# Two-layer encoder with differential, dilated and cross attention plus convolutional FFN

A Trainium2 kernel in Tile, and a series of changes to it. Each change is traced through the code, then its result is given.

The kernel runs a two-layer encoder on 512 rows of width 1024: differential self-attention in layer 0, dilated self-attention in layer 1, and in both a cross attention over 256 memory rows and a convolution-gated FFN. Weights lie in `wall` as units of 128 by 1024 values, which `fetch` reads strictly in stream order, mostly through `expect`, `pump` and `unit`, and `evac` splits into a high and a low part in tags `whi` and `wlo`; `mm3` adds three products of these parts in PSUM. The tensor queue keeps the order of the code through `manual_schedule`, and `weave` places the next projection's matmuls between attention steps, while the other engines' work is ordered by priority, with waits and slot releases generated from each tile's accesses. `OutNorm` does the output projection, residual and layer norm per block of 128 rows, stores the result to a DRAM tile `y{ln}`, and transposes it for the next stage through delayed `turn` calls; the last one stores to `out` and has no `turn`.

## The kernel

This version passes the check below.

~~~python
from contextlib import ExitStack
import numpy as np
import concourse.bass as bass
import concourse.tile as tile
from concourse import mybir
from concourse._compat import with_exitstack
F32 = mybir.dt.float32
F32R = mybir.dt.float32r
BF16 = mybir.dt.bfloat16
AF = mybir.ActivationFunctionType
ALU = mybir.AluOpType
AX = mybir.AxisListType
D = 1024
SEQ = 512
MEM = 256
FF = 2816
NJ = FF // 128
DH = 8
LH = 16
XH = 4
ALPHA = 4.0 ** 0.25
EPS = 1e-5
NEG = -1e30
LOOK = 4
LEAD = 0.05
LEADF = 0.4
LEADX = 0.35
NORM = 7000
V1_AT = 2
LATER = -30
TURN0, TURNS, VALUES = 0.2, 0.2, 0.95
LAG = 2
UB = 3
URGENT = 400
WARM = 8
PUMP = (0, 1, 2, 4)
def _perm(a):
    return a
def _unperm(a):
    return a
def _kt(a):
    k, n = a.shape
    return a.reshape(k // 128, 128, n).transpose(1, 0, 2).reshape(128, -1)
def _n_unit(w, u, half):
    return _kt(w[u * 256:(u + 1) * 256, half * 512:(half + 1) * 512])
def _nat_units(w):
    return [_n_unit(w, u, half) for half in range(2) for u in range(w.shape[0] // 256)]
def _out_units(w):
    nu = w.shape[0] // 256
    return [_n_unit(w, u, half) for u, half in _out_order(nu)]
def _out_order(nu):
    if nu > 4:
        return [(u, half) for u in range(nu) for half in range(2)]
    return [(0, 0), (1, 0), (0, 1), (1, 1), (2, 0), (2, 1), (3, 0), (3, 1)]
def _t_unit(w, c0):
    return _kt(w[:, c0:c0 + 128])
def _wall(i):
    u = []
    def cross(l):
        wq, wkv, wo = i["xatt_w_q"][l], i["xatt_w_kv"][l], i["xatt_w_o"][l]
        memT = i["mem"][0].T
        a = [_kt(memT[h * 512:(h + 1) * 512]) for h in range(2)]
        b = [_t_unit(wkv, m * 128) for m in range(8)]
        b += _nat_units(wkv[:, D:])
        b += [_t_unit(wq, m * 128) for m in range(8)]
        return a, b + _out_units(wo)
    def ffn(l):
        wi, wo = i["ffn_w_in"][l], i["ffn_w_out"][l]
        a = []
        for j in range(NJ):
            a += [_t_unit(wi, j * 128), _t_unit(wi, FF + j * 128)]
        return a + _out_units(wo)
    xT = _perm(i["x"][0]).T
    w = i["diff_w_qkv"][0]
    vu = _nat_units(w[:, 2 * D:])
    for n in range(4):
        u += [_kt(xT[n * 256:(n + 1) * 256]), vu[n]]
    for h in range(DH):
        u += [_t_unit(w, h * 128), _t_unit(w, D + h * 128)]
        if h == V1_AT:
            u += vu[4:]
    a, b = cross(0)
    o = _out_units(i["diff_w_o"][0])
    u += o + a + b + ffn(0)
    w = i["dil_w_qkv"][0]
    def qk(p):
        return [_t_unit(w, (3 * g + s) * D + p * 128) for g in range(3) for s in range(2)]
    for p in range(LH // 2):
        u += qk(p)
        if p % 2 == 0:
            cols = [((3 * g + 2) * D + (p + j) * 128, 128) for j in range(2) for g in (1, 2)]
            v = np.concatenate([w[:, c:c + n] for c, n in cols], axis=1)
            u += [_kt(v[n * 256:(n + 1) * 256]) for n in range(4)]
            v = w[:, 2 * D + p * 128:2 * D + (p + 2) * 128]
            u += [_kt(v[n * 512:(n + 1) * 512]) for n in range(2)]
    a, b = cross(1)
    o = _out_units(i["dil_w_o"][0])
    u += o + a + b + ffn(1)
    return np.concatenate([np.ascontiguousarray(a).ravel() for a in u])
def _tables():
    p, j = np.arange(128)[:, None], np.arange(896)[None]
    full = -np.abs(p + 384 - j)
    k = np.arange(256)[None]
    inner = np.abs(64 + p - k)
    last = np.where((p < 64) & (k >= 128), np.abs(p + 192 - k), 9999)
    edge = np.where((p >= 64) & (k < 128), np.abs(p - 64 - k), last)
    near = [np.where(d <= 64, -d, NEG) for d in (inner, edge)]
    d = np.abs(p - np.arange(128)[None])
    far = [np.where(d <= 64, -4 * d, NEG), np.where(d % 4 == 0, -4 * d, NEG)]
    dil = np.concatenate(near + far, axis=1)
    return full.astype(np.float32), dil.astype(np.float32), np.eye(128, dtype=np.float32)
@with_exitstack
def encoder(ctx: ExitStack, tc: tile.TileContext, wall, xin, lam, subln, conv, lngb, tabf, tabd, eye, out):
    nc = tc.nc
    PS = bass.MemoryType.PSUM
    const = ctx.enter_context(tc.tile_pool(name="const", bufs=1))
    acts = ctx.enter_context(tc.tile_pool(name="acts", bufs=2))
    wp = ctx.enter_context(tc.tile_pool(name="wp", bufs=6))
    st = ctx.enter_context(tc.tile_pool(name="st", bufs=4))
    dram = ctx.enter_context(tc.tile_pool(name="dram", bufs=1, space=bass.MemoryType.DRAM))
    pa = ctx.enter_context(tc.tile_pool(name="pa", bufs=2, space=PS))
    ctx.enter_context(tc.manual_schedule(engines={mybir.EngineType.PE}))
    ident = const.tile([128, 128], F32, name="ident")
    mhalf = const.tile([128, 4], F32, name="mhalf")
    nc.vector.memset(mhalf, -0.5)
    nc.scalar.copy(mhalf, mhalf)
    warm = wp.tile([128, 1024], BF16, tag="wlo", name="warm")[:, :512]
    nc.vector.memset(warm, 0.0)
    ps = pa.tile([128, 512], F32, tag="a", name="ps_a")
    for n in range(WARM):
        nc.tensor.matmul(ps, warm[:, :128], warm, start=True, stop=True)
    state = {"off": 0, "n": 0}
    plan, queue = [], []
    look = {"n": LOOK}
    def fetch(n, parts=1, eng=nc.sync):
        raw = wp.tile([128, 1024], F32, tag="raw", name=f"raw{state['n']}", bufs=4)
        o = state["off"]
        src = wall[o:o + 128 * n].rearrange("(p n) -> p n", n=n)
        for c in range(parts):
            f = sl(c, n // parts)
            state["dma"] = eng.dma_start(raw[:, f], src[:, f])
        state["off"] = o + 128 * n
        state["n"] += 1
        return raw
    def halves():
        hi = wp.tile([128, 1024], F32R, tag="whi", name=f"whi{state['n']}")
        lo = wp.tile([128, 1024], F32R, tag="wlo", name=f"wlo{state['n']}")
        return hi, lo
    def split(n):
        raw = fetch(n)
        hi, lo = halves()
        with tc.high_priority(offset=LATER):
            evac(raw[:, :n], hi[:, :n], lo[:, :n])
        return hi, lo
    def expect(*items):
        plan.extend(items)
    def pump(k):
        while plan and len(queue) < k:
            if callable(plan[0]):
                if not plan[0]():
                    break
                plan.pop(0)
            else:
                queue.append(split(plan.pop(0)))
    def unit():
        pump(1 + look["n"])
        return queue.pop(0)
    def evac(ps, hi, lo, scale=None):
        if scale is None:
            nc.scalar.copy(hi, ps)
            nc.vector.tensor_tensor(lo, ps, hi.bitcast(F32), op=ALU.subtract)
        else:
            nc.scalar.mul(hi, ps, scale)
            nc.vector.scalar_tensor_tensor(lo, ps, scale, hi.bitcast(F32), op0=ALU.mult, op1=ALU.subtract)
    pe = {"now": 0.0}
    due = []
    def tick(dt):
        pe["now"] += dt
        while due and due[0][0] <= pe["now"]:
            due.pop(0)[1]()
    def flush():
        while due:
            due.pop(0)[1]()
    def mm3(ps, ah, al, bh, bl, start, stop):
        nc.tensor.matmul(ps, ah, bh, start=start, stop=False)
        nc.tensor.matmul(ps, ah, bl, start=False, stop=False)
        nc.tensor.matmul(ps, al, bh, start=False, stop=stop)
        n = 1
        for d in ps.shape[1:]:
            n *= d
        tick(max(3 * 216 * n // 512, 324))
    def bank(pool, tag):
        return pool.tile([128, 512], F32, tag=tag, name="ps_" + tag)
    def sl(k, n=128):
        return slice(k * n, k * n + n)
    def t_proj(ps, act, n=SEQ):
        xh, xl = act
        wh, wl = unit()
        for k in range(8):
            mm3(ps[:, :n], wh[:, sl(k)], wl[:, sl(k)], xh[:, k, :n], xl[:, k, :n], k == 0, k == 7)
            yield 3 * 216 * n // 512
    class Halves:
        def __init__(self, pss, act):
            self.pss, self.act = pss, act
            self.us = [unit() for _ in pss]
            self.half(0)
        def half(self, hf):
            xh, xl = self.act
            t = sl(hf, 256)
            for (wh, wl), ps in zip(self.us, self.pss):
                for k in range(8):
                    mm3(ps[:, t], wh[:, sl(k)], wl[:, sl(k)], xh[:, k, t], xl[:, k, t], k == 0, k == 7)
    def run(gen):
        for _ in gen:
            pass
    def take(gen, t):
        while t > 0:
            d = next(gen, None)
            if d is None:
                break
            t -= d
    def weave(main, fills, lead):
        cur, spent = 0, 0.0
        for pos in main:
            while cur < min(int(pos), len(fills)):
                run(fills[cur][0])
                cur, spent = cur + 1, 0.0
            while cur < len(fills):
                gen, total = fills[cur][:2]
                goal = (pos + (fills[cur] + (lead,))[2] - cur) * total
                d = 0
                while spent < goal and d is not None:
                    d = next(gen, None)
                    spent += d or 0
                if d is not None:
                    break
                cur, spent = cur + 1, 0.0
        for fill in fills[cur:]:
            run(fill[0])
    def new_act(name):
        h = acts.tile([128, 8, 512], F32R, tag="ah", name=name + "h")
        l = acts.tile([128, 8, 512], F32R, tag="al", name=name + "l")
        return h, l
    def places(where):
        if not callable(where):
            return lambda n: bank(*where)
        two = []
        def at(n):
            if not two:
                two.extend(where())
            return two[n]
        return at
    class OutNorm:
        def __init__(self, ln, nk, ktile):
            self.ln, self.nk, self.ktile = ln, nk, ktile
            self.acc, self.us, self.done = {}, {}, set()
            self.order = _out_order(nk // 2)
        def part(self, u, q, hf):
            wh, wl = self.us[u, hf]
            for j in range(2):
                k = 2 * u + j
                ah, al = self.ktile(k)
                t, w = sl(q), sl(j, 512)
                mm3(self.acc[q][hf], ah[:, t], al[:, t], wh[:, w], wl[:, w], k == 0, k == self.nk - 1)
                yield 648
            self.done.add((u, q, hf))
        def load(self, u, hf):
            while (u, hf) not in self.us:
                self.us[self.order.pop(0)] = unit()
        def early(self, q, banks):
            self.acc[q] = banks()
            for u, hf in _out_order(4)[:6]:
                self.load(u, hf)
                yield from self.part(u, q, hf)
        def finish(self, banks, first, res, last, turns, lead_in, rows=None):
            ln, nu = self.ln, self.nk // 2
            with ExitStack() as c:
                if rows is None:
                    tp = c.enter_context(tc.tile_pool(name=f"tail{ln}", bufs=1, reuse_waits="tile"))
                    rows = lambda n, dt=F32: tp.tile([128, D], dt, name=f"row{n}")
                gb = [rows(n) for n in range(2)]
                for n in range(2):
                    nc.scalar.dma_start(gb[n], bass.AP(lngb.tensor, lngb.offset + (ln * 2 + n) * D,
                                                       [[0, 128], [1, D]]))
                xs = [rows(2 + q) for q in range(4)]
                tmp, sq = rows(6), rows(7, BF16)
                for q in range(4):
                    nc.scalar.dma_start(xs[q], res[sl(q), :])
                ynext, act = None, None
                if not last:
                    ynext = dram.tile([SEQ, D], F32, name=f"y{ln}")
                    act = new_act(f"x{ln}")
                def left(u, q, hf):
                    if (u, q, hf) not in self.done:
                        run(self.part(u, q, hf))
                look["n"] = 0
                for us, qs in first:
                    for u in us:
                        self.load(*u)
                    for q in qs:
                        if q not in self.acc:
                            self.acc[q] = banks(q)
                    for u in us:
                        for q in qs:
                            left(u[0], q, u[1])
                ready = 0.0
                for q in range(4):
                    for n, hf in ((q, 0), (1, 0), (q, 1)) if q == 0 else ((q, 0), (q, 1)):
                        for u in range(nu):
                            self.load(u, hf)
                            left(u, n, hf)
                    self.norm(q, xs[q], gb, out if last else ynext, tmp, sq)
                    pump(PUMP[q])
                    if not last:
                        ready = max(ready, pe["now"]) + NORM
                        for n in range(2):
                            due.append((ready + 700 * n,
                                        lambda q=q, n=n, x=xs[q], where=places(turns(q)):
                                        self.turn(q, n, x, act, where(n))))
                look["n"] = LOOK
                led = lead_in(act)
                flush()
                return act, ynext, led
        def norm(self, q, xs, gb, dst, tmp, sq):
            sm = st.tile([128, 6], F32, name="sm6", tag="sm6")
            for hf in range(2):
                f = sl(hf, 512)
                nc.vector.scalar_tensor_tensor(xs[:, f], xs[:, f], ALPHA, self.acc[q][hf],
                                               op0=ALU.mult, op1=ALU.add, accum_out=sm[:, hf:hf + 1])
            nmu, ss, ve, rs = (sm[:, n:n + 1] for n in range(2, 6))
            nc.vector.tensor_scalar(nmu, sm[:, 0:1], sm[:, 1:2], -1.0 / D, op0=ALU.add, op1=ALU.mult)
            nc.scalar.activation(sq, xs, AF.Square, bias=nmu, accum_out=ss)
            for n in range(2):
                f = sl(n, 512)
                nc.vector.scalar_tensor_tensor(tmp[:, f], xs[:, f], nmu, gb[0][:, f], op0=ALU.add, op1=ALU.mult)
            nc.vector.tensor_scalar(ve, ss, 1.0 / D, EPS, op0=ALU.mult, op1=ALU.add)
            nc.gpsimd.tensor_tensor(rs, ve, mhalf[:, 0:1], op=ALU.pow)
            for n in range(2):
                f = sl(n, 512)
                nc.vector.scalar_tensor_tensor(xs[:, f], tmp[:, f], rs, gb[1][:, f], op0=ALU.mult, op1=ALU.add)
                nc.scalar.dma_start(dst[sl(q), f], xs[:, f])
        def turn(self, q, n, xs, act, ps):
            tps = ps.rearrange("p (a b) -> p a b", b=128)
            for k in range(4):
                nc.tensor.transpose(tps[:, k, :], xs[:, sl(n * 4 + k)], ident)
            pe["now"] += 440
            d = (slice(None), sl(n, 4), sl(q))
            with tc.high_priority(offset=URGENT):
                evac(tps, act[0][d], act[1][d])
    def mem_load(mt):
        if mt is None:
            return False
        for n in range(2):
            raw = fetch(1024)
            f = sl(n, 4)
            evac(raw, mt[0][:, f, :].rearrange("p a b -> p (a b)"), mt[1][:, f, :].rearrange("p a b -> p (a b)"))
        return True
    def mem_keys(mt, kv, ms):
        for m in ms:
            ps = bank(pa, "a")
            run(t_proj(ps, mt, MEM))
            with tc.high_priority(offset=URGENT):
                evac(ps[:, :MEM], kv[0][:, m, :], kv[1][:, m, :])
    def mem_values(mt, kv, pz):
        mh, ml = mt
        for hf in range(2):
            pss = [bank(pz, "o") for q in range(2)]
            for u in range(4):
                wh, wl = unit()
                for q in range(2):
                    for j in range(2):
                        k = 2 * u + j
                        w = sl(j, 512)
                        mm3(pss[q], mh[:, k, sl(q)], ml[:, k, sl(q)], wh[:, w], wl[:, w], k == 0, k == 7)
            for q in range(2):
                evac(pss[q], kv[2][:, q, sl(hf, 512)], kv[3][:, q, sl(hf, 512)])
    def stack_q(ps, q0, q1, s0, s1):
        a, b = slice(0, 64), slice(64, 128)
        nc.scalar.mul(q0[a, :], ps[a, :], s0)
        nc.scalar.mul(q1[b, :], ps[b, :], s1)
        nc.vector.scalar_tensor_tensor(q0[b, :], ps[a, :], s0, q0[a, :].bitcast(F32), op0=ALU.mult, op1=ALU.subtract)
        nc.vector.scalar_tensor_tensor(q1[a, :], ps[b, :], s1, q1[b, :].bitcast(F32), op0=ALU.mult, op1=ALU.subtract)
    def stack_k(ps, k0, k1, kl):
        a, b = slice(0, 64), slice(64, 128)
        nc.scalar.copy(k0[a, :], ps[a, :])
        nc.scalar.copy(k1[b, :], ps[b, :])
        nc.vector.tensor_tensor(kl[a, :], ps[a, :], k0[a, :].bitcast(F32), op=ALU.subtract)
        nc.vector.tensor_tensor(kl[b, :], ps[b, :], k1[b, :].bitcast(F32), op=ALU.subtract)
        nc.scalar.copy(k0[b, :], ps[a, :])
        nc.scalar.copy(k1[a, :], ps[b, :])
    def stacked_scores(Ss, t, qs, ks, kl):
        for c, S in enumerate(Ss):
            nc.tensor.matmul(S, qs[c][:, t], ks[c], start=True, stop=False)
        for c, S in enumerate(Ss):
            h = sl(c, 64)
            nc.tensor.matmul(S, qs[c][h, t], kl[h, :], start=False, stop=True)
    def diff_attention(act, oT, pz, vp, ap, on_):
        V = vp.tile([128, 4, D], F32, name="V")
        tab = vp.tile([128, 896], F32, name="tabf")
        sub = vp.tile([128, 128], F32, name="sub")
        lm = vp.tile([128, 4, 64], F32, name="lm")
        lp = vp.tile([128, 2, 64], F32, name="lp")
        ls = vp.tile([128, 4], F32, name="ls")
        nlam = vp.tile([128, 1], F32, name="nlam")
        def vproj0():
            pss = [bank(pa, "a") if q < 2 else bank(pz, "o") for q in range(4)]
            xh, xl = act
            for u in range(4):
                n = 1 if u else 2
                raws = fetch(1024, n), fetch(1024, n, nc.sync if u else nc.scalar)
                wh, wl = halves()
                for c in range(n):
                    f, w = slice(2 * u + c, 2 * u + 2 if c or n == 1 else 2 * u + 1), sl(c, 1024 // n)
                    evac(raws[0][:, w], xh[:, f, :].rearrange("p a b -> p (a b)"),
                         xl[:, f, :].rearrange("p a b -> p (a b)"))
                    evac(raws[1][:, w], wh[:, w], wl[:, w])
                for j in range(2):
                    k = 2 * u + j
                    w = sl(j, 512)
                    for q in range(4):
                        mm3(pss[q], xh[:, k, sl(q)], xl[:, k, sl(q)], wh[:, w], wl[:, w], k == 0, k == 7)
            for q in range(4):
                (nc.scalar.copy if q % 2 else nc.vector.tensor_copy)(V[:, q, 0:512], pss[q])
        def vproj1():
            us = [unit() for _ in range(4)]
            for q in range(4):
                ps = bank(pa, "a")
                for k in range(8):
                    wh, wl = us[k // 2]
                    w = sl(k % 2, 512)
                    mm3(ps, act[0][:, k, sl(q)], act[1][:, k, sl(q)], wh[:, w], wl[:, w], k == 0, k == 7)
                    yield 648
                (nc.scalar.copy if q % 2 else nc.vector.tensor_copy)(V[:, q, 512:1024], ps)
        qk = {}
        def proj(h):
            sc = 0.125 * 2.0 ** (h + 1)
            ps = bank(pa, "a")
            yield from t_proj(ps, act)
            q = [ap.tile([128, 512], F32R, tag=f"q{c}", name="q") for c in range(2)]
            stack_q(ps, q[0], q[1], sc, sc)
            ps = bank(pa, "a")
            yield from t_proj(ps, act)
            k = [ap.tile([128, 512], F32R, tag=f"k{c}", name="k") for c in range(3)]
            stack_k(ps, *k)
            qk[h] = q, k[:2], k[2]
            if h == V1_AT:
                yield from vproj1()
        def scores(h, q):
            slope = 2.0 ** -(h + 1)
            es = []
            sm = st.tile([128, 2], F32, name="sm")
            Ss = [bank(pz, "s") for c in range(2)]
            stacked_scores(Ss, sl(q), *qk[h])
            for c, S in enumerate(Ss):
                u = ap.tile([128, 512], F32, tag=f"u{c}", name="u", bufs=UB if c == 0 else 2)
                m = st.tile([128, 1], F32, tag=f"m{c}", name="m")
                nc.vector.tensor_tensor_reduce(out=u, in0=S, in1=tab[:, (3 - q) * 128:(7 - q) * 128],
                                               scale=-slope, scalar=3.0e38, op0=ALU.add, op1=ALU.min, accum_out=m)
                nc.scalar.activation(u, u, AF.Exp, bias=m, scale=-1.0, accum_out=sm[:, c:c + 1])
                es.append(u)
            rc = st.tile([128, 3], F32, name="rc", bufs=6)
            nc.vector.reciprocal(rc[:, 0:2], sm)
            nc.vector.scalar_tensor_tensor(rc[:, 2:3], rc[:, 1:2], nlam, sm[:, 0:1], op0=ALU.mult, op1=ALU.mult)
            nc.vector.scalar_tensor_tensor(es[0], es[1], rc[:, 2:3], es[0], op0=ALU.mult, op1=ALU.add)
            return es[0], rc[:, 0:1]
        def turn(p):
            tp = bank(pz, "t").rearrange("p (a b) -> p a b", b=128)
            for k in range(4):
                nc.tensor.transpose(tp[:, k, :], p[:, sl(k)], ident)
            PT = ap.tile([128, 4, 128], F32, tag="PT", name="PT")
            nc.scalar.copy(PT, tp)
            return PT
        def values(h, q, PT, rc, on):
            o = bank(pz, "o")[:, :128]
            for k in range(4):
                nc.tensor.matmul(o, PT[:, k, :], V[:, k, sl(h)], start=k == 0, stop=k == 3)
            sq = ap.tile([128, 128], F32, tag="sq", name="sq")
            ss = st.tile([128, 2], F32, name="ss")
            nc.scalar.activation(sq, o, AF.Square, scale=rc, accum_out=ss[:, 0:1])
            nc.vector.tensor_scalar(ss[:, 1:2], ss[:, 0:1], 1.0 / 128, EPS, op0=ALU.mult, op1=ALU.add)
            rr = st.tile([128, 1], F32, name="rr")
            nc.gpsimd.tensor_tensor(rr, ss[:, 1:2], mhalf[:, 0:1], op=ALU.pow)
            nc.vector.tensor_tensor(rr, rr, rc, op=ALU.mult)
            nc.vector.scalar_tensor_tensor(on[:, q, :], o, rr, sub, op0=ALU.mult, op1=ALU.mult)
        def close(h, on):
            tp = bank(pz, "t")
            for q in range(4):
                nc.tensor.transpose(tp[:, sl(q)], on[:, q, :], ident)
            evac(tp, oT[0][:, h, :], oT[1][:, h, :])
        late = on_.early(1, lambda: [bank(pz, "s") for _ in range(2)])
        def main():
            n = 4 * DH
            P, PT, on = {}, {}, {}
            for i in range(n + LAG + 2):
                seg = min(i // 4, DH - 1)
                base = (i - 4 * seg) / (4.0 if seg < DH - 1 else LAG + 5.0)
                step = 1.0 / 12 if seg < DH - 1 else 1.0 / (3 * LAG + 15)
                yield seg + base
                if i < n:
                    P[i] = scores(i // 4, i % 4)
                else:
                    take(late, 1900)
                yield seg + base + step
                j = i - LAG
                if 0 <= j < n:
                    p, rc = P.pop(j)
                    PT[j] = turn(p), rc
                yield seg + base + 2 * step
                j = i - LAG - 1
                if 0 <= j < n:
                    if j % 4 == 0:
                        on[j // 4] = ap.tile([128, 4, 128], F32, tag="on", name="on")
                    values(j // 4, j % 4, *PT.pop(j), on[j // 4])
                j = i - LAG - 2
                if 0 <= j < n and j % 4 == 3:
                    close(j // 4, on.pop(j // 4))
        vproj0()
        with tc.issue_after(state["dma"].ins):
            nc.sync.dma_start(tab, tabf)
            nc.sync.dma_start(ident, eye)
            nc.sync.dma_start(sub, bass.AP(subln.tensor, subln.offset, [[0, 128], [1, 128]]))
            nc.sync.dma_start(lm, bass.AP(lam.tensor, lam.offset, [[0, 128], [64, 4], [1, 64]]))
        nc.vector.tensor_scalar_mul(sub, sub, 0.8)
        nc.vector.tensor_tensor(lp[:, 0, :], lm[:, 0, :], lm[:, 1, :], op=ALU.mult)
        nc.vector.tensor_tensor(lp[:, 1, :], lm[:, 2, :], lm[:, 3, :], op=ALU.mult)
        nc.vector.reduce_sum(ls[:, 0:2], lp, axis=AX.X)
        nc.scalar.activation(ls[:, 2:4], ls[:, 0:2], AF.Exp)
        nc.vector.scalar_tensor_tensor(nlam, ls[:, 3:4], -0.2, ls[:, 2:3], op0=ALU.add, op1=ALU.subtract)
        run(proj(0))
        weave(main(), [(proj(h + 1), 10368 * (3 if h + 1 == V1_AT else 1)) for h in range(DH - 1)]
              + [(on_.early(0, lambda: [bank(pa, "a") for _ in range(2)]), 7776)], LEADF)
        run(late)
    def dil_attention(act, oT, pools, vp, ap, on_, led):
        tab = vp.tile([128, 768], F32, name="tabd")
        nc.scalar.dma_start(tab, tabd)
        NP = LH // 2
        qk, v0, v12, st0, st12, O = {}, {}, {}, {}, {}, {}
        def keys(x, b):
            return x[:, b:b + 2, :] if b < 3 else x[:, ::3, :]
        def classes(x):
            return x.rearrange("p (k r) -> p r k", r=4)
        def place(p, g, s, ps):
            sc = [0.125 * 2.0 ** ((2 * p + c + 1) / 2.0) for c in range(2)]
            f = ap.tile([128, 4, 128], F32, tag=f"f{g}{s}", name="f")
            if s == 0:
                for c in range(2):
                    h = sl(c, 64)
                    if g:
                        nc.scalar.mul(f[h], classes(ps)[h], sc[c])
                        continue
                    flat = f.rearrange("p a b -> p (a b)")
                    nc.scalar.mul(flat[h, 0:448], ps[h, 64:512], sc[c])
                    nc.scalar.mul(flat[h, 448:512], ps[h, 0:64], sc[c])
            else:
                nc.vector.tensor_copy(f, classes(ps) if g else ps.rearrange("p (a b) -> p a b", b=128))
            return f
        led.half(1)
        led = [place(0, n // 2, n % 2, ps) for n, ps in enumerate(led.pss)]
        psS, pt = pools()
        def proj(p):
            r = led if p == 0 else []
            for n in range(len(r), 6):
                ps = bank(pa, "a")
                yield from t_proj(ps, act)
                r.append(place(p, n // 2, n % 2, ps))
            qk[p] = r
            if p % 2:
                return
            for kind in (1, 0):
                n = 512 if kind else 256
                us = [unit() for _ in range(n // 128)]
                Vs = (v12 if kind else v0)[p // 2] = []
                for q in range(4):
                    ps = bank(pa, "a")[:, :n]
                    for k in range(8):
                        wh, wl = us[k * n // 1024]
                        w = sl(k % (1024 // n), n)
                        xh, xl = ((classes(x[:, k, :])[:, q, :] if kind else x[:, k, sl(q)]) for x in act)
                        mm3(ps, xh, xl, wh[:, w], wl[:, w], k == 0, k == 7)
                        yield 648 * n // 512
                    V = ap.tile([128, n], F32, tag=f"V{kind}", name="V", bufs=8)
                    (nc.scalar.copy if q % 2 else nc.vector.tensor_copy)(V, ps)
                    Vs.append(V)
        def scores(p, v):
            (q0, k0, q1, k1, q2, k2) = qk[p]
            if v == 0:
                st0[p] = ap.tile([128, 4, 4], F32, tag="st0", name="st0")
                st12[p] = ap.tile([128, 4, 4], F32, tag="st12", name="st12")
            bs = 2 * v, 2 * v + 1
            Ss = {(b, c): psS.tile([128, 512], F32, tag="s", name="S") for b in bs for c in range(2)}
            for b in bs:
                for q_, k_, f in ((q0, keys(k0, b), slice(0, 256)), (q1, k1[:, b, :], slice(256, 384)),
                                  (q2, k2[:, b, :], slice(384, 512))):
                    for c in range(2):
                        h = sl(c, 64)
                        nc.tensor.matmul(Ss[b, c][:, f], q_[h, b, :], k_[h], start=True, stop=True)
            us = []
            for (b, c), S in Ss.items():
                u = ap.tile([128, 512], F32, tag="u", name="u", bufs=4)
                slope = 2.0 ** (-(2 * p + c + 1) / 2.0)
                for n, s in enumerate((st0[p], st12[p])):
                    f = sl(n, 256)
                    t = tab[:, 512:768] if n else tab[:, sl(b // 3, 256)]
                    m = s[:, b, 2 * c:2 * c + 1]
                    nc.vector.tensor_tensor_reduce(out=u[:, f], in0=S[:, f], in1=t, scale=-slope,
                                                   scalar=3.0e38, op0=ALU.add, op1=ALU.min, accum_out=m)
                    nc.scalar.activation(u[:, f], u[:, f], AF.Exp, bias=m, scale=-1.0,
                                         accum_out=s[:, b, 2 * c + 1:2 * c + 2])
                us.append(u)
            if v == 1:
                O[p] = [ap.tile([128, 512], F32, tag=f"O{n}", name="O", bufs=1) for n in range(2)], factors(p)
            return us
        def factors(p):
            eng = nc.gpsimd
            sd = dram.tile([SEQ, 4], F32, name=f"sd{p}")
            fd = dram.tile([2, 2, SEQ], F32, name=f"fd{p}")
            a, b = st0.pop(p), st12.pop(p)
            eng.dma_start(sd[64:448, :].rearrange("(b p) k -> p b k", p=128), a[:, 0:3, :])
            eng.dma_start(sd[448:512, :], a[0:64, 3, :])
            eng.dma_start(sd[0:64, :], a[64:128, 3, :])
            x = ap.tile([128, 4, 4], F32, tag="x0", name="x0")
            eng.dma_start(x, sd.rearrange("(k r) c -> k r c", r=4))
            ms = [t.rearrange("p r (c k) -> p k c r", k=2) for t in (x, b)]
            w = ap.tile([128, 2, 2, 4], F32, tag="w0", name="w0")
            e = ap.tile([128, 2, 2, 4], F32, tag="w1", name="w1")
            z = ap.tile([128, 2, 4], F32, tag="w2", name="w2")
            nc.vector.tensor_tensor(z, ms[0][:, 0], ms[1][:, 0], op=ALU.min)
            for n in range(2):
                nc.vector.tensor_tensor(w[:, :, n], z, ms[n][:, 0], op=ALU.subtract)
            nc.scalar.activation(e, w, AF.Exp)
            for n in range(2):
                nc.vector.tensor_tensor(w[:, :, n], e[:, :, n], ms[n][:, 1], op=ALU.mult)
            nc.vector.tensor_tensor(z, w[:, :, 0], w[:, :, 1], op=ALU.add)
            nc.vector.reciprocal(z, z)
            for n in range(2):
                nc.vector.tensor_tensor(w[:, :, n], e[:, :, n], z, op=ALU.mult)
            eng.dma_start(fd.rearrange("c s (k r) -> k c s r", r=4), w)
            F = ap.tile([128, 2, 512], F32, tag="F", name="F", bufs=1)
            for c in range(2):
                f = fd[c]
                eng.dma_start(F[sl(c, 64)], bass.AP(f.tensor, f.offset, [[0, 64], [SEQ, 2], [1, SEQ]]))
            return F
        def turn(u, n):
            tp = bank(pt, "t").rearrange("p (a b) -> p a b", b=128)
            for k in range(4):
                nc.tensor.transpose(tp[:, k, :], u[:, sl(k)], ident)
            PT = ap.tile([128, 4, 128], F32, tag="PT", name="PT", bufs=4)
            (nc.scalar.copy if n % 2 else nc.vector.tensor_copy)(PT, tp)
            return PT
        def values(p, v, PTs):
            o = bank(pt, "t")
            for x in range(2):
                b = 2 * v + x
                for n in range(4):
                    for c in range(2):
                        if n < 2:
                            V = v0[p // 2][b + n if b < 3 else 3 * n][:, (p % 2) * 128 + c * 64:]
                        else:
                            V = v12[p // 2][b][:, (p % 2) * 256 + (n - 2) * 128 + c * 64:]
                        nc.tensor.matmul(o[sl(c, 64), sl(2 * (n // 2) + x)], V[:, :64], PTs[2 * x + c][:, n, :],
                                         start=n % 2 == 0, stop=n % 2 == 1)
            (o0, o12), F = O[p]
            if v == 0:
                nc.scalar.copy(o0[:, 64:320], o[:, 0:256])
            else:
                nc.scalar.copy(o0[:, 320:512], o[:, 0:192])
                nc.scalar.copy(o0[:, 0:64], o[:, 192:256])
            nc.vector.tensor_copy(classes(o12)[:, sl(v, 2), :], o[:, 256:512].rearrange("p (r k) -> p r k", r=2))
            if v == 1:
                nc.vector.tensor_tensor(o0, o0, F[:, 0], op=ALU.mult)
                nc.vector.tensor_tensor(o12, o12, F[:, 1], op=ALU.mult)
                nc.vector.tensor_tensor(o0, o0, o12, op=ALU.add)
                evac(o0, oT[0][:, p, :], oT[1][:, p, :])
        def two_banks():
            return [psS.tile([128, 512], F32, tag="s", name="S") for _ in range(2)]
        late = on_.early(1, two_banks)
        def main():
            n = 2 * NP
            us = {}
            for i in range(n + 1):
                seg, step = (i // 2, 1 / 2.0) if i < n - 2 else (NP - 1, 1 / 3.0)
                pos = seg + (i - 2 * seg) * step
                yield pos
                if i < n:
                    us[i] = scores(i // 2, i % 2)
                else:
                    take(late, 1300)
                if i > 0:
                    PTs = []
                    for k in range(4):
                        yield pos + (TURN0 + TURNS * k) * step
                        PTs.append(turn(us[i - 1][k], k))
                    yield pos + VALUES * step
                    if i == n:
                        take(late, 1300)
                    values((i - 1) // 2, (i - 1) % 2, PTs)
        run(proj(0))
        weave(main(), [(proj(p + 1), 6 * 5184 + 31104 * (p % 2)) for p in range(NP - 1)]
              + [(on_.early(0, lambda: [bank(pa, "a") for _ in range(2)]), 7776, 0.0)], LEAD)
        run(late)
        return two_banks, pt
    def cross_attention(act, kv, oT, pz, ap, on_):
        kh, kl, vh, vl = kv
        qs = {}
        def proj(h):
            qh = ap.tile([128, 2, 512], F32R, tag="xqh", name="xqh")
            ql = ap.tile([128, 2, 512], F32R, tag="xql", name="xql")
            for n in range(2):
                ps = bank(pa, "a")
                yield from t_proj(ps, act)
                evac(ps, qh[:, n, :], ql[:, n, :], 0.0625)
            qs[h] = qh, ql
        def scores(h, q):
            qh, ql = qs[h]
            t = sl(q)
            S = bank(pz, "s")[:, :MEM]
            for e in range(2):
                m = 2 * h + e
                mm3(S, qh[:, e, t], ql[:, e, t], kh[:, m, :], kl[:, m, :], e == 0, e == 1)
            mx = st.tile([128, 1], F32, tag="m", name="mx")
            nc.vector.reduce_max(mx, S, axis=AX.X, negate=True)
            e_ = ap.tile([128, MEM], F32, tag="e", name="e", bufs=4)
            sm = st.tile([128, 2], F32, name="sm")
            nc.scalar.activation(e_, S, AF.Exp, bias=mx, scale=1.0, accum_out=sm[:, 0:1])
            nc.vector.reciprocal(sm[:, 1:2], sm[:, 0:1])
            nc.vector.tensor_scalar_mul(e_, e_, sm[:, 1:2])
            return e_
        def values(h, PT):
            for e in range(2):
                o = bank(pz, "o")
                for k in range(2):
                    cc = slice(h * 256 + e * 128, h * 256 + e * 128 + 128)
                    mm3(o, vh[:, k, cc], vl[:, k, cc], PT[0][:, k, :], PT[1][:, k, :], k == 0, k == 1)
                evac(o, oT[0][:, 2 * h + e, :], oT[1][:, 2 * h + e, :])
        late = on_.early(1, lambda: [bank(pz, "s") for _ in range(2)])
        def main():
            n = 4 * XH
            es, tp, PT = {}, None, {}
            for i in range(n + 3):
                seg = min(i // 4, XH - 1)
                base = (i - 4 * seg) / (4.0 if seg < XH - 1 else 6.0)
                step = 1.0 / 8 if seg < XH - 1 else 1.0 / 12
                yield seg + base
                if i < n:
                    es[i] = scores(i // 4, i % 4)
                else:
                    take(late, 2000)
                yield seg + base + step
                j = i - 1
                if 0 <= j < n:
                    h, q = j // 4, j % 4
                    if q == 0:
                        PT[h] = [ap.tile([128, 2, 512], F32R, tag="PT" + x, name="PT" + x) for x in "hl"]
                    if q % 2 == 0:
                        tp = bank(pz, "t").rearrange("p (a b) -> p a b", b=256)
                    e_ = es.pop(j)
                    for k in range(2):
                        nc.tensor.transpose(tp[:, k, sl(q % 2)], e_[:, sl(k)], ident)
                    if q % 2 == 1:
                        f = sl(q // 2, 256)
                        evac(tp, PT[h][0][:, :, f], PT[h][1][:, :, f])
                j = i - 2
                if 0 <= j < n and j % 4 == 3:
                    values(j // 4, PT.pop(j // 4))
        run(proj(0))
        weave(main(), [(proj(h + 1), 10368) for h in range(XH - 1)]
              + [(on_.early(0, lambda: [bank(pa, "a") for _ in range(2)]), 7000, 0.4)], LEADX)
        run(late)
    def ffn(l, act, pz, hs, led):
        with ExitStack() as c:
            gp = c.enter_context(tc.tile_pool(name=f"gp{l}", bufs=2, reuse_waits="tile"))
            cw = gp.tile([128, NJ, 4], F32, name="cw", bufs=1)
            nc.scalar.dma_start(cw, conv[l])
            def tail(j, pg, pv):
                g = gp.tile([128, 512], F32, tag="g", name="g")
                nc.scalar.activation(g, pg, AF.Identity, bias=cw[:, j, 3:4], scale=cw[:, j, 1:2])
                for w, d, n in ((2, g[:, 0:511], pg[:, 1:512]), (0, g[:, 1:512], pg[:, 0:511])):
                    nc.vector.scalar_tensor_tensor(d, n, cw[:, j, w:w + 1], d, op0=ALU.mult, op1=ALU.add)
                nc.scalar.activation(g, g, AF.Gelu)
                h = gp.tile([128, 512], F32, tag="h", name="h")
                nc.vector.tensor_tensor(h, g, pv, op=ALU.mult)
                hi, lo = hs(j)
                nc.scalar.copy(hi, h)
                nc.vector.tensor_tensor(lo, h, hi.bitcast(F32), op=ALU.subtract)
            led.half(1)
            pss = led.pss
            tail(0, pss[0], pss[1])
            tail(1, pss[2], pss[3])
            for j in range(2, NJ):
                pg, pv = bank(pa, "a"), bank(pz, "o")
                run(t_proj(pg, act))
                run(t_proj(pv, act))
                tail(j, pg, pv)
    def others(name):
        return tc.tile_pool(name=name, bufs=2, space=PS, reuse_waits="tile")
    act = new_act("x")
    res = xin
    mems = [{}, {}]
    U = [1024] * 8
    for l in range(2):
        if l == 0:
            expect(*U, *U, *([1024] * 4))
        else:
            for p in range(LH // 2):
                expect(*([1024] * (6 if p % 2 else 12)))
        expect(*U, lambda m=mems[l]: mem_load(m.get("mt")))
        expect(*U, *U, *U, *U, *([1024] * (3 * NJ)))
    for l in range(2):
        mt_kv = mems[l]
        oT = new_act(f"o{l}")
        o_ = oT
        on = OutNorm(3 * l, 8, lambda k, o_=o_: (o_[0][:, k, :], o_[1][:, k, :]))
        with ExitStack() as cz:
            c2, c3 = ExitStack(), ExitStack()
            def memory():
                kvp = c2.enter_context(tc.tile_pool(name=f"kv{l}", bufs=1, reuse_waits="tile"))
                kv = [kvp.tile([128, 8, MEM] if n < 2 else [128, 2, D], F32R, name=f"kv{n}") for n in range(4)]
                mp = c3.enter_context(tc.tile_pool(name=f"mp{l}", bufs=1, reuse_waits="tile"))
                mt_kv["mt"] = [mp.tile([128, 8, MEM], F32R, name="m" + x) for x in "hl"]
                return kv
            if l == 0:
                pz = cz.enter_context(others("pz0"))
                with ExitStack() as c:
                    vp = c.enter_context(tc.tile_pool(name="vp0", bufs=1, reuse_waits="tile"))
                    ap = c.enter_context(tc.tile_pool(name="ap0", bufs=2, reuse_waits="tile"))
                    diff_attention(act, oT, pz, vp, ap, on)
                kv = memory()
                act, res, _ = on.finish(lambda q: [bank(pz, "t" if q == 2 else "o") for _ in range(2)],
                                        [(((0, 0), (1, 0)), (2, 3))], res, False,
                                        lambda q: (pa, "a") if q == 0 else (pz, "s"),
                                        lambda a: mem_keys(mt_kv["mt"], kv, range(3)))
            else:
                with ExitStack() as cp:
                    def pools():
                        cpz.close()
                        psS = cp.enter_context(tc.tile_pool(name="psS", bufs=4, space=PS, reuse_waits="tile"))
                        return psS, cp.enter_context(others("pt"))
                    with ExitStack() as c:
                        vp = c.enter_context(tc.tile_pool(name="vp1", bufs=1, reuse_waits="tile"))
                        ap = c.enter_context(tc.tile_pool(name="ap1", bufs=2, reuse_waits="tile"))
                        two, pt = dil_attention(act, oT, pools, vp, ap, on, led)
                    kv = memory()
                    act, res, _ = on.finish(lambda q: two() if q == 2 else [bank(pt, "t") for _ in range(2)],
                                            [(((0, 0), (1, 0)), (2, 3))], res, False,
                                            lambda q: two if q else (pa, "a"),
                                            lambda a: mem_keys(mt_kv["mt"], kv, range(3)))
                pz = cz.enter_context(others("pz1"))
            with c3:
                mem_keys(mt_kv["mt"], kv, range(3, 8))
                mem_values(mt_kv["mt"], kv, pz)
            oT = new_act(f"c{l}")
            o2 = oT
            on = OutNorm(3 * l + 1, 8, lambda k, o_=o2: (o_[0][:, k, :], o_[1][:, k, :]))
            with ExitStack() as c:
                ap = c.enter_context(tc.tile_pool(name=f"xa{l}", bufs=2, reuse_waits="tile"))
                cross_attention(act, kv, oT, pz, ap, on)
            act, res, led = on.finish(lambda q: [bank(pz, "t" if q == 2 else "o") for _ in range(2)],
                                      [(((0, 0), (1, 0)), (2, 3))], res, False,
                                      lambda q: (pa, "a") if q == 0 else (pz, "s"),
                                      lambda a: Halves([bank(pa, "a"), bank(pz, "o"), bank(pa, "a"), bank(pz, "o")], a))
            c2.close()
            with ExitStack() as c:
                fp = c.enter_context(tc.tile_pool(name=f"ff{l}", bufs=1, reuse_waits="tile"))
                f8 = new_act(f"f{l}")
                g8 = [fp.tile([128, 2, 512], F32R, tag=f"g{n}", name="g") for n in range(NJ - 8)]
                def hs(j, f8=f8, g8=g8):
                    return tuple(x[:, j, :] for x in f8) if j < 8 else (g8[j - 8][:, 0, :], g8[j - 8][:, 1, :])
                ffn(l, act, pz, hs, led)
                where = [(pa, "a"), (pz, "s"), (pz, "t"), (pz, "o")]
                first = [(us, qs) for us in [((0, 0), (0, 1), (1, 0), (1, 1))] for qs in ((1, 2), (0, 3))]
                first += [(((u, 0), (u, 1)), (1, 2, 0, 3)) for u in range(2, 8)]
                act, res, led = OutNorm(3 * l + 2, NJ, hs).finish(
                    lambda q: [bank(*where[q]) for _ in range(2)], first, res, l == 1,
                    lambda q: where[q] if q < 2 else (pz, "s"),
                    lambda a: Halves([bank(pa, "a"), bank(pa, "a"), bank(pz, "t"), bank(pz, "t")], a) if a else None,
                    lambda n, dt=F32: fp.tile([128, D], dt, tag=f"g{n}", name="row"))
            if l == 0:
                cpz = cz.pop_all()
def kernel(**inputs):
    import concourse.bacc as _bacc
    import concourse.tile as _tile
    from concourse import mybir as _mybir
    from concourse.bass_utils import run_bass_kernel_spmd as _run
    i = {k: np.asarray(v) for k, v in inputs.items()}
    tabf, tabd, eye = _tables()
    cw = np.concatenate([i["ffn_conv_w"], i["ffn_conv_b"][:, None]], axis=1)
    ins = {
        "wall": _wall(i),
        "x": _perm(i["x"][0]),
        "lam": i["diff_lambda"][0],
        "subln": i["diff_subln"],
        "conv": cw.reshape(2, 4, NJ, 128).transpose(0, 3, 2, 1),
        "lngb": np.stack([i["ln_g"].reshape(6, D), i["ln_b"].reshape(6, D)], axis=1),
        "tabf": tabf,
        "tabd": tabd,
        "eye": eye,
    }
    nc = _bacc.Bacc("TRN2", target_bir_lowering=False, num_devices=1)
    arrays, args = {}, []
    for name, a in ins.items():
        a = np.ascontiguousarray(a)
        arrays[f"in_{name}_dram"] = a
        args.append(nc.dram_tensor(f"in_{name}_dram", a.shape, _mybir.dt.from_np(a.dtype), kind="ExternalInput").ap())
    args.append(nc.dram_tensor("out_0_dram", (SEQ, D), F32, kind="ExternalOutput").ap())
    with _tile.TileContext(nc) as tc:
        encoder(tc, *args)
    r = _run(nc, [arrays], core_ids=[0])
    return np.ascontiguousarray(_unperm(r.results[0]["out_0_dram"])).reshape(1, SEQ, D)
~~~

## The check

Each version is built for the chip and then run in the instruction-level simulator with its race detector on. The run must end, and the outputs must be finite and agree with the reference within bounds. A version can fail by a data race (a PSUM bank conflict among them), a semaphore race, a deadlock, NaN or inf, wrong values, a read of memory that it has not written, or a refusal by the build. The simulator fills memory that was never written with NaN and refuses most reads of bytes that still belong to an earlier tile. Tile gives a tile its slot at its first write; tiles of one tag take their slots in the order in which the code first writes them, while other ready work may be reordered; a deadlock over slots is found when the kernel is built.

## Change 1, to the kernel above

This one passes the check and is taken as given; some later changes start from it.

~~~diff
--- before.py
+++ after.py
@@ -34,10 +34,6 @@
 URGENT = 400
 WARM = 8
 PUMP = (0, 1, 2, 4)
-def _perm(a):
-    return a
-def _unperm(a):
-    return a
 def _kt(a):
     k, n = a.shape
     return a.reshape(k // 128, 128, n).transpose(1, 0, 2).reshape(128, -1)
@@ -70,7 +66,7 @@
         for j in range(NJ):
             a += [_t_unit(wi, j * 128), _t_unit(wi, FF + j * 128)]
         return a + _out_units(wo)
-    xT = _perm(i["x"][0]).T
+    xT = i["x"][0].T
     w = i["diff_w_qkv"][0]
     vu = _nat_units(w[:, 2 * D:])
     for n in range(4):
@@ -886,7 +882,7 @@
     cw = np.concatenate([i["ffn_conv_w"], i["ffn_conv_b"][:, None]], axis=1)
     ins = {
         "wall": _wall(i),
-        "x": _perm(i["x"][0]),
+        "x": i["x"][0],
         "lam": i["diff_lambda"][0],
         "subln": i["diff_subln"],
         "conv": cw.reshape(2, 4, NJ, 128).transpose(0, 3, 2, 1),
@@ -905,4 +901,4 @@
     with _tile.TileContext(nc) as tc:
         encoder(tc, *args)
     r = _run(nc, [arrays], core_ids=[0])
-    return np.ascontiguousarray(_unperm(r.results[0]["out_0_dram"])).reshape(1, SEQ, D)
+    return np.ascontiguousarray(r.results[0]["out_0_dram"]).reshape(1, SEQ, D)
~~~

## Change 2, on top of change 1

~~~diff
--- before.py
+++ after.py
@@ -631,7 +631,7 @@
             for n in range(2):
                 nc.vector.tensor_tensor(w[:, :, n], e[:, :, n], z, op=ALU.mult)
             eng.dma_start(fd.rearrange("c s (k r) -> k c s r", r=4), w)
-            F = ap.tile([128, 2, 512], F32, tag="F", name="F", bufs=1)
+            F = ap.tile([128, 2, 512], F32, tag="F", name="F")
             for c in range(2):
                 f = fd[c]
                 eng.dma_start(F[sl(c, 64)], bass.AP(f.tensor, f.offset, [[0, 64], [SEQ, 2], [1, SEQ]]))
@@ -640,7 +640,7 @@
             tp = bank(pt, "t").rearrange("p (a b) -> p a b", b=128)
             for k in range(4):
                 nc.tensor.transpose(tp[:, k, :], u[:, sl(k)], ident)
-            PT = ap.tile([128, 4, 128], F32, tag="PT", name="PT", bufs=4)
+            PT = ap.tile([128, 4, 128], F32, tag="PT", name="PT", bufs=5)
             (nc.scalar.copy if n % 2 else nc.vector.tensor_copy)(PT, tp)
             return PT
         def values(p, v, PTs):
~~~

The change gives the tag `F` in `dil_attention` the default two slots of pool `ap1` instead of one, and raises the tag `PT` from four slots to five. Two things are to be checked: whether `ap1` with the added slots fits in SBUF beside every pool open then, and whether each `F` and `PT` tile keeps its slot until `values` has read it.

Per partition, `ap1` holds six `f{g}{s}` tags of two 2 KiB slots, 24 KiB; `V1`, eight of 2 KiB, 16; `V0`, eight of 1 KiB, 8; `u`, four of 2 KiB, 8; `O0` and `O1`, 4; and 704 bytes for `st0`, `st12`, `x0`, `w0`, `w1` and `w2`. One 4 KiB `F` and four 2 KiB `PT` bring the version it starts from to 72 KiB and 704 bytes. The diff adds 4 and 2 KiB, which makes 78 KiB and 704 bytes.

Open beside it are `acts` with four 16 KiB tiles, 64 KiB; `wp` with twelve 4 KiB halves and four `raw`, 64; `tabd`, 3; `const` and `st`, about 1.6. The Trainium skill's SBUF page gives about 208 KiB usable, so about 75 remain: room for 72.7, not for 78.7.

`factors(p)` fills `F` at step 2p+1 and `values(p, 1)` reads it at 2p+2; each step's four `PT` are read by its closing `values`. Lifetimes hold with the added slots, but the build cannot place the pool.

Verdict: the build refuses it.

Result: the version was refused by the build.

~~~text
ValueError: Not enough space for pool "ap1" with 78.6875 kb per partition, max_allocated=0 in MemoryType.SB. There was 75.25 kb per partition left
  Pool allocated at kernel.py:836
  line 902, in kernel: encoder(tc, *args)
~~~

## Change 3, to the kernel above

~~~diff
--- before.py
+++ after.py
@@ -272,7 +272,7 @@
             for u, hf in _out_order(4)[:6]:
                 self.load(u, hf)
                 yield from self.part(u, q, hf)
-        def finish(self, banks, first, res, last, turns, lead_in, rows=None):
+        def finish(self, banks, first, res, last, turns, lead_in, rows=None, then=(), norm=NORM):
             ln, nu = self.ln, self.nk // 2
             with ExitStack() as c:
                 if rows is None:
@@ -280,12 +280,12 @@
                     rows = lambda n, dt=F32: tp.tile([128, D], dt, name=f"row{n}")
                 gb = [rows(n) for n in range(2)]
                 for n in range(2):
-                    nc.scalar.dma_start(gb[n], bass.AP(lngb.tensor, lngb.offset + (ln * 2 + n) * D,
+                    nc.gpsimd.dma_start(gb[n], bass.AP(lngb.tensor, lngb.offset + (ln * 2 + n) * D,
                                                        [[0, 128], [1, D]]))
                 xs = [rows(2 + q) for q in range(4)]
                 tmp, sq = rows(6), rows(7, BF16)
                 for q in range(4):
-                    nc.scalar.dma_start(xs[q], res[sl(q), :])
+                    nc.gpsimd.dma_start(xs[q], res[sl(q), :])
                 ynext, act = None, None
                 if not last:
                     ynext = dram.tile([SEQ, D], F32, name=f"y{ln}")
@@ -305,6 +305,12 @@
                             left(u[0], q, u[1])
                 ready = 0.0
                 for q in range(4):
+                    for us, qs in then if q == 2 else ():
+                        for n in qs:
+                            for u in us:
+                                self.load(*u)
+                                left(u[0], n, u[1])
+                        pump(len(queue) + 1)
                     for n, hf in ((q, 0), (1, 0), (q, 1)) if q == 0 else ((q, 0), (q, 1)):
                         for u in range(nu):
                             self.load(u, hf)
~~~

The change moves the `gb` and `xs` loads in `finish` from the scalar queue to the gpsimd queue and adds parameters `then` and `norm`, with a loop over `then` at `q == 2`. Two things are to be checked: whether each `xs` load from `res` waits for the scalar-queue stores that wrote it, and whether the default `then=()` leaves the order of `load`, `left` and `pump` intact.

`res` is `xin` in the first `finish` and afterwards the `ynext` that the preceding one returned, a tile of pool `dram`. `norm` fills each row block with two `nc.scalar.dma_start(dst[sl(q), f], xs[:, f])`, and `nc.gpsimd.dma_start(xs[q], res[sl(q), :])` reads both halves. The Trainium skill's DMA page says that only a full completion count shows that data has landed. Because `ynext` is a tracked tile, the load waits for both stores' completion from whichever queue it is issued.

In the FFN the `gb` and `xs` rows use tags `g0` to `g5`, so those loads also wait until `first` has read `g8[0]` to `g8[5]`, units u = 4 to 6. These matmuls read weights and `hs` tiles, which need nothing from the waiting gpsimd loads, so no circle closes.

`for us, qs in then if q == 2 else ():` walks `then`. The `finish` calls give six positional arguments, the FFN's a seventh that binds `rows`, so `then` stays `()`. The loop makes zero trips, its `pump` included, and `ready` still adds `NORM`.

Verdict: it passes the check.

Result: the version passed the check.

## Change 4, on top of change 1

~~~diff
--- before.py
+++ after.py
@@ -34,6 +34,7 @@
 URGENT = 400
 WARM = 8
 PUMP = (0, 1, 2, 4)
+V_PLAN = {0: ((1, 0), (0, 0)), 2: ((1, 1),), 3: ((0, 1),), 4: ((1, 2),), 6: ((1, 3),)}
 def _kt(a):
     k, n = a.shape
     return a.reshape(k // 128, 128, n).transpose(1, 0, 2).reshape(128, -1)
@@ -81,14 +82,16 @@
     w = i["dil_w_qkv"][0]
     def qk(p):
         return [_t_unit(w, (3 * g + s) * D + p * 128) for g in range(3) for s in range(2)]
+    def wide(cols):
+        v = np.concatenate([w[:, c:c + n] for c, n in cols], axis=1)
+        return [_kt(v[n * 256:(n + 1) * 256]) for n in range(4)]
     for p in range(LH // 2):
         u += qk(p)
-        if p % 2 == 0:
-            cols = [((3 * g + 2) * D + (p + j) * 128, 128) for j in range(2) for g in (1, 2)]
-            v = np.concatenate([w[:, c:c + n] for c, n in cols], axis=1)
-            u += [_kt(v[n * 256:(n + 1) * 256]) for n in range(4)]
-            v = w[:, 2 * D + p * 128:2 * D + (p + 2) * 128]
-            u += [_kt(v[n * 512:(n + 1) * 512]) for n in range(2)]
+        for kind, n in V_PLAN.get(p, ()):
+            if kind == 0:
+                u += wide([(2 * D + n * 512, 512)])
+            else:
+                u += wide([((3 * g + 2) * D + (2 * n + j) * 128, 128) for j in range(2) for g in (1, 2)])
     a, b = cross(1)
     o = _out_units(i["dil_w_o"][0])
     u += o + a + b + ffn(1)
~~~

The change makes `_wall` lay out the value weights of the dilated layer by `V_PLAN`, in 512-column units spread over pairs 0, 2, 3, 4 and 6. Two things are to be checked: whether the order and column layout of these units match what `proj` in `dil_attention` takes from `unit()`, and whether the unit counts and sizes given to `expect` still cover `wall` exactly.

Number this section's units from 0. `led` takes four and `proj(0)` two for `place`; `proj(0)` then takes four for `kind` 1, then `n // 128` = 2 for `kind` 0. The new `_wall` writes `qk(0)` at 0–5 and the `(1, 0)` units at 6–9, with matching columns. At 10–13 it writes four `(0, 0)` units of 256 rows by 512 columns.

`proj(0)` takes 10 and 11 and cuts each by `w = sl(k % (1024 // n), n)` into four row tiles of 256 columns. In unit 10 the second 256 columns are row tile 0, columns 256–511, so `k == 1` multiplies activation rows 128–255 by weights of rows 0–127. Units 12 and 13 remain queued; `proj(1)` takes them as its first query and key weights, and `qk(1)` arrives two units late.

The layout counts 14+6+10+10+10+6+10+6 = 72 units and `expect` 4·12 + 4·6 = 72, all of 128 by 1024. Every fetch stays inside `wall` and the section ends aligned, so nothing stops the run. `V0` and pair 1's scores are computed from wrong weights, and the output is wrong.

Verdict: it gives wrong values.

Result: the version gave wrong values.

~~~text
output 0 (1, 512, 1024): relative error 1.846e-01 (under 2e-2 is asked for); farthest at (0, 14, 716): -1.123374581336975 for -0.07555878907442093
~~~

## Change 5, on top of change 3

~~~diff
--- before.py
+++ after.py
@@ -28,12 +28,13 @@
 NORM = 7000
 V1_AT = 2
 LATER = -30
-TURN0, TURNS, VALUES = 0.2, 0.2, 0.95
+TURNS, VALUES = (0.25, 0.25, 0.6, 0.6), 0.999
 LAG = 2
 UB = 3
 URGENT = 400
 WARM = 8
 PUMP = (0, 1, 2, 4)
+BY_UNIT = [((u,), (2, 3)) for u in ((2, 0), (0, 1), (1, 1), (2, 1))]
 def _perm(a):
     return a
 def _unperm(a):
@@ -318,7 +319,7 @@
                     self.norm(q, xs[q], gb, out if last else ynext, tmp, sq)
                     pump(PUMP[q])
                     if not last:
-                        ready = max(ready, pe["now"]) + NORM
+                        ready = max(ready, pe["now"]) + norm
                         for n in range(2):
                             due.append((ready + 700 * n,
                                         lambda q=q, n=n, x=xs[q], where=places(turns(q)):
@@ -344,7 +345,7 @@
             for n in range(2):
                 f = sl(n, 512)
                 nc.vector.scalar_tensor_tensor(xs[:, f], tmp[:, f], rs, gb[1][:, f], op0=ALU.mult, op1=ALU.add)
-                nc.scalar.dma_start(dst[sl(q), f], xs[:, f])
+                (nc.sync if dst is out else nc.gpsimd).dma_start(dst[sl(q), f], xs[:, f])
         def turn(self, q, n, xs, act, ps):
             tps = ps.rearrange("p (a b) -> p a b", b=128)
             for k in range(4):
@@ -499,19 +500,16 @@
             P, PT, on = {}, {}, {}
             for i in range(n + LAG + 2):
                 seg = min(i // 4, DH - 1)
-                base = (i - 4 * seg) / (4.0 if seg < DH - 1 else LAG + 5.0)
-                step = 1.0 / 12 if seg < DH - 1 else 1.0 / (3 * LAG + 15)
+                base = (i - 4 * seg) / (4.0 if seg < DH - 1 else LAG + 6.0)
                 yield seg + base
                 if i < n:
                     P[i] = scores(i // 4, i % 4)
                 else:
                     take(late, 1900)
-                yield seg + base + step
                 j = i - LAG
                 if 0 <= j < n:
                     p, rc = P.pop(j)
                     PT[j] = turn(p), rc
-                yield seg + base + 2 * step
                 j = i - LAG - 1
                 if 0 <= j < n:
                     if j % 4 == 0:
@@ -602,7 +600,10 @@
                         nc.tensor.matmul(Ss[b, c][:, f], q_[h, b, :], k_[h], start=True, stop=True)
             us = []
             for (b, c), S in Ss.items():
-                u = ap.tile([128, 512], F32, tag="u", name="u", bufs=4)
+                if (p, v) == (NP - 1, 0):
+                    u = ap.tile([128, 512], F32, tag="V1", name="u", bufs=8)
+                else:
+                    u = ap.tile([128, 512], F32, tag="u", name="u", bufs=4)
                 slope = 2.0 ** (-(2 * p + c + 1) / 2.0)
                 for n, s in enumerate((st0[p], st12[p])):
                     f = sl(n, 256)
@@ -651,7 +652,8 @@
             for k in range(4):
                 nc.tensor.transpose(tp[:, k, :], u[:, sl(k)], ident)
             PT = ap.tile([128, 4, 128], F32, tag="PT", name="PT", bufs=4)
-            (nc.scalar.copy if n % 2 else nc.vector.tensor_copy)(PT, tp)
+            with tc.high_priority(offset=URGENT):
+                (nc.scalar.copy if n % 2 else nc.vector.tensor_copy)(PT, tp)
             return PT
         def values(p, v, PTs):
             o = bank(pt, "t")
@@ -689,12 +691,12 @@
                 yield pos
                 if i < n:
                     us[i] = scores(i // 2, i % 2)
-                else:
-                    take(late, 1300)
                 if i > 0:
                     PTs = []
                     for k in range(4):
-                        yield pos + (TURN0 + TURNS * k) * step
+                        yield pos + TURNS[k] * step
+                        if i == n and k % 2 == 0:
+                            take(late, 2600 if k else 1300)
                         PTs.append(turn(us[i - 1][k], k))
                     yield pos + VALUES * step
                     if i == n:
~~~

The change retimes both attention loops, moves the `norm` stores to the sync and gpsimd queues, raises the dilated `PT` copies' priority, and puts one scores step's `u` tiles in tag `V1`. Two things are to be checked: whether the `V` tiles whose `V1` slots `u` takes have had their last read in `values`, and whether every `ynext` store lands before a later `finish` loads it into `xs`.

Tag `V1` has eight slots of 2 KiB. `proj` of pairs 0, 2, 4 and 6 writes four `V` each, so `v12[2]` and `v12[3]` occupy the slots last. `main` yields position 7 at i = 14, where `weave` has run every `proj` up to pair 7, and `scores(7, 0)` then writes its four `u` as tiles 17 to 20. They take the slots of `v12[2]`, which serves pairs 4 and 5 and is last read by `values(5, 1)` at i = 12. The tensor queue follows the code, so that read stands ahead of the matmuls of `scores(7, 0)`. `scores(7, 1)` returns to tag `u`, whose tiles of (6, 1) were turned at i = 14. The tile sizes match, so `ap1` does not grow. The retimed yields move filler matmuls only, and the first score of each head or pair still follows a yield of its own number.

`dst is out` is true only in the last `finish`; every `ynext` store goes on the gpsimd queue, like the later `xs` load. The Trainium skill's DMA page says that one queue does not order two transfers. `ynext` is a tracked tile, and each `xs[q]` load reads both halves that `norm` stored, so it waits for both completions.

Verdict: it passes the check.

Result: the version passed the check.

## Change 6, on top of change 5

~~~diff
--- before.py
+++ after.py
@@ -836,7 +836,8 @@
                 act, res, _ = on.finish(lambda q: [bank(pz, "t" if q == 2 else "o") for _ in range(2)],
                                         [(((0, 0), (1, 0)), (2, 3))], res, False,
                                         lambda q: (pa, "a") if q == 0 else (pz, "s"),
-                                        lambda a: mem_keys(mt_kv["mt"], kv, range(3)))
+                                        lambda a: mem_keys(mt_kv["mt"], kv, range(8)),
+                                                then=BY_UNIT, norm=9000)
             else:
                 with ExitStack() as cp:
                     def pools():
@@ -851,10 +852,10 @@
                     act, res, _ = on.finish(lambda q: two() if q == 2 else [bank(pt, "t") for _ in range(2)],
                                             [(((0, 0), (1, 0)), (2, 3))], res, False,
                                             lambda q: two if q else (pa, "a"),
-                                            lambda a: mem_keys(mt_kv["mt"], kv, range(3)))
+                                            lambda a: mem_keys(mt_kv["mt"], kv, range(8)),
+                                            then=BY_UNIT, norm=9000)
                 pz = cz.enter_context(others("pz1"))
             with c3:
-                mem_keys(mt_kv["mt"], kv, range(3, 8))
                 mem_values(mt_kv["mt"], kv, pz)
             oT = new_act(f"c{l}")
             o2 = oT
~~~

The change computes all eight `mem_keys` blocks inside the `lead_in` of the `finish` after self-attention, and passes `then=BY_UNIT` and `norm=9000` there. Two things are to be checked: whether the `whi` and `wlo` slots of the units in `BY_UNIT` stay held until rows 2 and 3 have used them, and whether each `turn` that `due` fires gets its PSUM bank without a wait cycle.

`early` has loaded six units for rows 0 and 1. `first` ends (0,0) and (1,0) with rows 2 and 3, and (3,0) and (3,1) take their slots. At `q == 2` the six slots of `whi` and `wlo` hold (2,0), (0,1), (1,1), (2,1), (3,0) and (3,1). `pump(PUMP[1])` traced one key unit, and the loop adds four. A release needs all readers, so each `BY_UNIT` unit frees its slot after `left` for row 3; four releases serve four key units, and the fifth waits for (3,0), last read by row 3. Rows 2 and 3 read no key unit, and `mem_keys` stands behind them on the tensor queue.

In layer 0 rows 0 to 3 accumulate in both `a`, `s`, `t` and `o` banks. `norm(0)` empties its `a` banks before it finishes the `xs[0]` that `turn` transposes; row 1 does the same with `s`. The turns of rows 2 and 3 take `s` after the preceding `evac`. In layer 1 the four `psS` slots pass from rows 1 and 2 to the turns the same way. Every bank wait depends on earlier tensor work only.

Verdict: it passes the check.

Result: the version passed the check.

## Change 7, on top of change 5

~~~diff
--- before.py
+++ after.py
@@ -281,12 +281,12 @@
                     rows = lambda n, dt=F32: tp.tile([128, D], dt, name=f"row{n}")
                 gb = [rows(n) for n in range(2)]
                 for n in range(2):
-                    nc.gpsimd.dma_start(gb[n], bass.AP(lngb.tensor, lngb.offset + (ln * 2 + n) * D,
+                    nc.scalar.dma_start(gb[n], bass.AP(lngb.tensor, lngb.offset + (ln * 2 + n) * D,
                                                        [[0, 128], [1, D]]))
                 xs = [rows(2 + q) for q in range(4)]
                 tmp, sq = rows(6), rows(7, BF16)
                 for q in range(4):
-                    nc.gpsimd.dma_start(xs[q], res[sl(q), :])
+                    nc.scalar.dma_start(xs[q], res[sl(q), :])
                 ynext, act = None, None
                 if not last:
                     ynext = dram.tile([SEQ, D], F32, name=f"y{ln}")
@@ -345,7 +345,7 @@
             for n in range(2):
                 f = sl(n, 512)
                 nc.vector.scalar_tensor_tensor(xs[:, f], tmp[:, f], rs, gb[1][:, f], op0=ALU.mult, op1=ALU.add)
-                (nc.sync if dst is out else nc.gpsimd).dma_start(dst[sl(q), f], xs[:, f])
+                nc.scalar.dma_start(dst[sl(q), f], xs[:, f])
         def turn(self, q, n, xs, act, ps):
             tps = ps.rearrange("p (a b) -> p a b", b=128)
             for k in range(4):
@@ -600,10 +600,7 @@
                         nc.tensor.matmul(Ss[b, c][:, f], q_[h, b, :], k_[h], start=True, stop=True)
             us = []
             for (b, c), S in Ss.items():
-                if (p, v) == (NP - 1, 0):
-                    u = ap.tile([128, 512], F32, tag="V1", name="u", bufs=8)
-                else:
-                    u = ap.tile([128, 512], F32, tag="u", name="u", bufs=4)
+                u = ap.tile([128, 512], F32, tag="u", name="u", bufs=4)
                 slope = 2.0 ** (-(2 * p + c + 1) / 2.0)
                 for n, s in enumerate((st0[p], st12[p])):
                     f = sl(n, 256)
@@ -652,8 +649,7 @@
             for k in range(4):
                 nc.tensor.transpose(tp[:, k, :], u[:, sl(k)], ident)
             PT = ap.tile([128, 4, 128], F32, tag="PT", name="PT", bufs=4)
-            with tc.high_priority(offset=URGENT):
-                (nc.scalar.copy if n % 2 else nc.vector.tensor_copy)(PT, tp)
+            (nc.scalar.copy if n % 2 else nc.vector.tensor_copy)(PT, tp)
             return PT
         def values(p, v, PTs):
             o = bank(pt, "t")
@@ -691,12 +687,12 @@
                 yield pos
                 if i < n:
                     us[i] = scores(i // 2, i % 2)
+                else:
+                    take(late, 1300)
                 if i > 0:
                     PTs = []
                     for k in range(4):
                         yield pos + TURNS[k] * step
-                        if i == n and k % 2 == 0:
-                            take(late, 2600 if k else 1300)
                         PTs.append(turn(us[i - 1][k], k))
                     yield pos + VALUES * step
                     if i == n:
@@ -836,7 +832,8 @@
                 act, res, _ = on.finish(lambda q: [bank(pz, "t" if q == 2 else "o") for _ in range(2)],
                                         [(((0, 0), (1, 0)), (2, 3))], res, False,
                                         lambda q: (pa, "a") if q == 0 else (pz, "s"),
-                                        lambda a: mem_keys(mt_kv["mt"], kv, range(3)))
+                                        lambda a: mem_keys(mt_kv["mt"], kv, range(8)),
+                                                then=BY_UNIT, norm=9000)
             else:
                 with ExitStack() as cp:
                     def pools():
@@ -851,10 +848,10 @@
                     act, res, _ = on.finish(lambda q: two() if q == 2 else [bank(pt, "t") for _ in range(2)],
                                             [(((0, 0), (1, 0)), (2, 3))], res, False,
                                             lambda q: two if q else (pa, "a"),
-                                            lambda a: mem_keys(mt_kv["mt"], kv, range(3)))
+                                            lambda a: mem_keys(mt_kv["mt"], kv, range(8)),
+                                            then=BY_UNIT, norm=9000)
                 pz = cz.enter_context(others("pz1"))
             with c3:
-                mem_keys(mt_kv["mt"], kv, range(3, 8))
                 mem_values(mt_kv["mt"], kv, pz)
             oT = new_act(f"c{l}")
             o2 = oT
~~~

The change returns the `finish` and `norm` DMAs to the scalar queue, undoes the `V1`, `PT` priority and `late` edits, moves all `mem_keys` into `lead_in`, and passes `then=BY_UNIT, norm=9000`. Two things are to be checked: whether units pumped during the `then` loop get `whi` and `wlo` slots without a wait cycle, and whether the `u` and `psS` slots free up in tensor-engine order.

When the `then` loop starts, the six `whi` and `wlo` slots belong to (2,0), (0,1), (1,1), (2,1), (3,0) and (3,1). One key unit is queued by `pump(PUMP[1])` and four more by `pump(len(queue) + 1)`. Their copies need slots that rows 2 and 3 release: four inside the loop, the fifth by (3,0) in row 3's own pass. A `turn` of row 0 falls due 9000 after `norm(0)`, while 1296 + 3·2592 = 9072 has passed after (1,1). It needs `norm(0)`, fed by row 0's matmuls, which precede the loop. Neither `norm(0)` nor any `left` reads a key unit, so no circle closes.

Step i puts `scores` of i, four `turn` of i−1 and `values` of i−1 on the tensor queue. The four `u` of step i take slots that the turns of step i free; the four `psS` banks of step i empty as those `u` are written, ahead of `scores` of i+1. At i = 16 `take(late, 1300)` asks for two banks; their reads wrote `u` of step 15 into slots freed by step 15's turns. Each release precedes its need.

Verdict: it passes the check.

Result: the version passed the check.

## Change 8, to the kernel above

~~~diff
--- before.py
+++ after.py
@@ -505,7 +505,6 @@
                 if 0 <= j < n:
                     p, rc = P.pop(j)
                     PT[j] = turn(p), rc
-                yield seg + base + 2 * step
                 j = i - LAG - 1
                 if 0 <= j < n:
                     if j % 4 == 0:
~~~

The change removes the yield between `turn` and `values` in `main` of `diff_attention`, so `weave` places no filler work between them. Two things are to be checked: whether the two `PT` slots and the `pz` banks of tags `t` and `o` are released in an order that the tensor queue can follow, and whether `weave` still finishes each `proj(h + 1)` before `scores` reads `qk[h + 1]`.

Step i of `main` puts `scores` of i, `turn` of i−2 and `values` of i−3 on the tensor queue, and without the yield the last two stand together. `turn` writes a `t` bank and `nc.scalar.copy(PT, tp)` moves it to one of two `PT` slots. One slot holds the tile of i−3; the other was freed by `values` of i−4 in step i−1. `values` of i−3 reads a `PT` copied from step i−1's transposes, so it needs nothing from the `turn` in front of it. Its `o` bank is freed by the Square and the write to `on`, and that tag's second slot was freed by the `close` four steps earlier. The `t` banks empty through the `PT` copy and `close`'s `evac`. Each release depends on earlier tensor work.

`scores(h, 0)` runs at i = 4h, after `yield seg + base` has given exactly h. At that position `while cur < min(int(pos), len(fills)):` runs fills 0 to h−1 to their end, and fill h−1 is `proj(h)`, which sets `qk[h]`. That yield remains, so each projection is complete before its first score.

Verdict: it passes the check.

Result: the version passed the check.
